# A change to a kernel

A Trainium2 kernel in raw Bass. Each change is traced through the code before it is run; then its result is given, and at the end why.

## The inputs

From the reference program:

~~~python
D_MODEL = 1024
BATCH = 1
SEQ = 512
DEPTH = 1
CHUNK = 64
Q_BLOCK = 128
TOKEN_BLOCK = 128
EPS = 1e-6
SB_HEADS = 8
SB_HEAD_DIM = 64
SB_WIDTH = SB_HEADS * SB_HEAD_DIM
MLA_HEADS = 8
MLA_NOPE_DIM = 64
MLA_ROPE_DIM = 32
MLA_QK_DIM = MLA_NOPE_DIM + MLA_ROPE_DIM
MLA_V_DIM = 64
MLA_Q_RANK = 384
MLA_KV_RANK = 256
MLA_WIDTH = MLA_HEADS * MLA_V_DIM
ROPE_THETA = 10000.0
MIX_WIDTH = SB_WIDTH + MLA_WIDTH
IN_SPLITS = (SB_WIDTH, 2 * SB_WIDTH, 3 * SB_WIDTH,
             3 * SB_WIDTH + MLA_Q_RANK,
             3 * SB_WIDTH + MLA_Q_RANK + MLA_KV_RANK)
IN_PROJ_WIDTH = 3 * SB_WIDTH + MLA_Q_RANK + MLA_KV_RANK + MLA_ROPE_DIM
PEER_HEADS = 8
PEER_N_KEYS = 128
PEER_N_EXPERTS = PEER_N_KEYS * PEER_N_KEYS
PEER_KEY_DIM = 256
PEER_HALF_DIM = PEER_KEY_DIM // 2
PEER_TOPK = 16
HEAD_DIM = 64
N_HEADS = D_MODEL // HEAD_DIM
ML_HEADS = N_HEADS // 4
FOX_HEADS = (N_HEADS - ML_HEADS) // 2
MOBA_HEADS = N_HEADS - ML_HEADS - FOX_HEADS
FOX_W = FOX_HEADS * HEAD_DIM
def setup_inputs(seed=0):
    out = dict(first_inputs(seed))
    for name, value in second_inputs(seed + 1).items():
        if name != "x":
            out[name + "_2"] = value
    return out
def setup_inputs(seed=0):
    import zlib
    import numpy as np
    out = dict(_drawn_inputs(seed))
    spreads = {}
    factors = {'attn_norm': 2.718,
     'cq_norm': 5.819,
     'ckv_norm': 3.772,
     'q_norm': 5.11,
     'k_norm': 5.144,
     'sb_out_norm': 5.322,
     'mla_out_norm': 5.332,
     'ffn_norm': 8.0,
     'peer_w_q': 5.248,
     'peer_sub_keys': 5.24,
     'peer_u': 5.77,
     'peer_v': 5.215,
     'b_ada_2': 7.261,
     'norm1_g_2': 8.0,
     'norm2_g_2': 22.819,
     'fox_f_bias_2': 25.389,
     'fox_q_g_2': 23.049,
     'fox_k_g_2': 25.532,
     'ml_conv_b_2': 64.0,
     'ml_i_bias_2': 64.0,
     'ml_f_bias_2': 43.493,
     'ml_h_g_2': 64.0,
     'moba_q_g_2': 24.601,
     'moba_k_g_2': 22.799,
     'ml_conv_w_2': 6.075}
    for name, (base, spread) in spreads.items():
        noise = np.random.default_rng([zlib.crc32(name.encode()), seed]).standard_normal(out[name].shape)
        drawn = base * np.exp(spread * noise) if base else spread * noise
        out[name] = __import__('jax').numpy.asarray(drawn.astype(out[name].dtype))
    for name, factor in factors.items():
        out[name] = (out[name] * factor).astype(out[name].dtype)
    return out
~~~

## The kernel

This version passes the check below. Parts that the changes do not touch are left out, as marked.

~~~python
from contextlib import ExitStack
import math
import numpy as np
import concourse.bass as bass
import concourse.mybir as mybir
F32 = mybir.dt.float32
F32R = mybir.dt.float32r
BF16 = mybir.dt.bfloat16
I32 = mybir.dt.int32
U32 = mybir.dt.uint32
ALU = mybir.AluOpType
ACT = mybir.ActivationFunctionType
AX = mybir.AxisListType.X
ds = bass.ds
P = 128
T = 512
TB = T // P
D = 1024
KD = D // P
EPS = 1e-6
MASKED = -1e30
SB_H, HD = 8, 64
SB_W = SB_H * HD
MLA_H, NOPE, ROPE, MLA_QK, MLA_V = 8, 64, 32, 96, 64
# ... lines 25 to 28 left out
PH, PK, PN, PD = 8, 16, 128, 128
# ... lines 30 to 43 left out
def program(nc, a, out):
    with ExitStack() as ctx:
# ... lines 46 to 50 left out
        def sem(name):
            return ctx.enter_context(nc.semaphore(name))
        psum = [ctx.enter_context(nc.psum_tensor(f"bank{i}", [P, 512], F32)) for i in range(2)]
        h_ps = ctx.enter_context(nc.psum_tensor("h_ps", [P, D], F32))
# ... lines 55 to 57 left out
        rows, rows_r = sb_twin("rows", [P, TB, D])
        hT, hT_r = sb_twin("hT", [P, KD, T])
        ident = sb("ident", [P, P])
# ... lines 61 to 76 left out
        stat = sb("stat", [P, 2, TB])
        rstd = sb("rstd", [P, 2, TB])
        ARENA = 38000
        arena_at = nc.sbuf_base
        arena = sb("arena", [P, ARENA])
# ... lines 82 to 94 left out
        at, place = 0, {}
# ... lines 96 to 102 left out
        def col(name, k):
            return vec[:, place[name][0] + k:place[name][0] + k + 1]
# ... lines 105 to 118 left out
        def counts_from_zero(sems):
            with nc.Block() as block:
                @block.gpsimd
                def _(pool):
                    for s in sems:
                        pool.sem_clear(s)
        norm_sems = [sem("norm_" + n) for n in ("squared", "mean_ready", "rstd_ready", "normed", "turned", "evacuated")]
        def norm_T(tag, src, segments, dst, dstT, gain_cols=None, shift_cols=None, gain_row=None,
                   ready=None, loads=None, scratch=None, pool_part=None, parts=None,
                   pe_first=None, dve_first=None, tbs=range(TB)):
# ... lines 129 to 136 left out
                    def _(sync):
                        loads(sync)
                if pool_part:
                    @block.gpsimd
                    def _(pool):
                        pool_part(pool)
# ... lines 143 to 211 left out
        attention_sems = [sem("att_" + n) for n in ("staged", "q_turned", "k_turned", "q_ready", "k_ready", "scores", "half",
                                           "ready_for_exp", "probs_ready", "probs_turned", "turned_out", "summed", "stored")]
        def attention(tag, kind, heads, K, scratch, stage, q_gain, k_gain, v, dst, mask, kbias=None,
                      decay=None, qk_T=None, loads=None):
# ... lines 216 to 239 left out
                    def _(sync):
                        loads(sync)
# ... lines 242 to 281 left out
                    def turn_probs(h, tb):
                        pe.wait_ge(probs_ready, TB * h + tb + 1 + AHEAD)
                        pe.wait_ge(turned_out, TB * h + tb + 1 + deep)
                        for j in range(tb + 1):
                            ins = nc.tensor.transpose(t_ps[tb % 2][:, j * P:(j + 1) * P],
                                                      probs[:, tb % 2, j * P:(j + 1) * P], ident[:, :])
                        ins.then_inc(turned, 1)
# ... lines 289 to 529 left out
        R = 6
        GT = 2 * P
        U_RING, V_RING, DIAG, Q_T, SC = 0, R * D, 2 * R * D, 2 * R * D + R * P, 2 * R * D + R * P + 2 * GT
        W_Q = SC + 2 * PH * 2 * PN
        KEYS_T = W_Q + KD * 2 * PD
        TK = KEYS_T + 2 * PH * PN
        PROJ_SB = TK + 1740
        Q_UP = PROJ_SB + TB * 3 * SB_W
# ... lines 538 to 549 left out
        ffn_gain = sb("ffn_gain", [P, D])
# ... lines 551 to 564 left out
        vec_loaded, vec_zeroed = sem("vec_loaded"), sem("vec_zeroed")
        pos_loaded, pos_float, pos_turned, gain_loaded = sem("pos_loaded"), sem("pos_float"), sem("pos_turned"), sem("gain_loaded")
        const_ready, vec_turned, vec_ready = sem("const_ready"), sem("vec_turned"), sem("vec_ready")
# ... lines 568 to 676 left out
            def _(act):
                act.wait_ge(angles, 2)
                nc.scalar.activation(sin[:, :, :].rearrange("p b j -> p (b j)"), ang[:, 3, :], ACT.Sin)
                nc.scalar.activation(cos[:, :, :].rearrange("p b j -> p (b j)"), ang[:, 4, :], ACT.Sin)
                act.wait_ge(vec_ready, 1)
                c0, n = place["c_2"]
                nc.scalar.activation(silu_c[:, :], vec[:, c0:c0 + n], ACT.Silu)
# ... lines 684 to 752 left out
            def _(act):
                for i, (c0, n) in enumerate(in_tiles):
                    for tb in range(TB):
                        act.wait_ge(in_summed, TB * i + tb + 1)
                        dst = proj_sb[:, tb, c0:c0 + n] if i < 4 else proj_lat[:, tb, c0 - CQ0:c0 - CQ0 + n]
                        nc.scalar.copy(dst, psum[(TB * i + tb) % 7][:, 0:n]).then_inc(in_copied, 1)
# ... lines 759 to 771 left out
        hT_flat = hT[:, :, :].rearrange("p k t -> p (k t)")
# ... lines 773 to 795 left out
            def _(sync):
                sync.dma_start(key_rows, a["peer_sub_keys"][0].rearrange("c h n d -> n (c h) d")).then_inc(keys_loaded, 16)
                for t in range(ADA_EARLY + 2, ADA_TILES):
                    load_ada(sync, t)
            @block.vector
            def _(dve):
                for t in range(ADA_EARLY, ADA_TILES):
                    ada_weigh(dve, t)
# ... lines 804 to 839 left out
            def _(pe):
                pe.wait_ge(keys_loaded, 16)
                for g in range(4):
                    for i in range(4):
                        ins = nc.tensor.transpose(psum[g][:, i * PN:(i + 1) * PN], key_rows[:, 4 * g + i, :], ident[:, :])
                    ins.then_inc(keys_turned, 1)
                for t in range(ADA_EARLY, ADA_TILES):
                    ada_turn(pe, t)
# ... lines 848 to 916 left out
        def after(engine, count, n):
            if n > 0:
# ... lines 919 to 925 stand in the diff
        def att_places(group, gap, offsets, sb_kT, mla_kT, sb_qT, mla_qT, s_ps, t_ps, o_ps, k_ps, q_ps, scratch, shared):
# ... lines 927 to 938 left out
        def due(p, slot, stage):
            at = slot - p.offsets[stage]
            u = at // p.gap
            return u + p.group * UNITS if at % p.gap == 0 and 0 <= u < UNITS else None
        def head_due(p, slot, lead):
            at = slot + lead
            n = at // (2 * p.gap)
            return n + p.group * UNITS // 2 if at % (2 * p.gap) == 0 and 0 <= n < UNITS // 2 else None
# ... lines 947 to 950 left out
        def turn_q(p, pe, head):
            kind, h, _, _, _ = head_bufs(p, head)
            K = MLA_QK if kind else HD
# ... lines 954 to 961 left out
        def turn_k(p, pe, head):
            kind, h, _, _, _ = head_bufs(p, head)
            K = MLA_QK if kind else HD
# ... lines 965 to 971 left out
        def copy_q(p, act, head):
            kind, h, n, qT, _ = head_bufs(p, head)
            K = MLA_QK if kind else HD
            act.wait_ge(pads_zeroed, p.group + 1)
            act.wait_ge(q_turned, head + 1)
            after(act, scored, 2 * (head - n) + 2)
            nc.scalar.activation(qT[0:K, :], p.q_ps[0:K, 0:GT], ACT.Copy,
                                 scale=gains[0:K, 0:1] if kind else float(HD) ** -0.5).then_inc(q_ready, 1)
        def copy_k(p, dve, head):
            kind, h, n, _, kT = head_bufs(p, head)
            K = MLA_QK if kind else HD
# ... lines 983 to 1049 left out
        def copy_probs(p, engine, copy, u):
            kind, h, tb, n = unit_of(p, u)
            engine.wait_ge(turned, u + 1)
            after(engine, summed, u)
            copy(p.probsT[:, 0:n], p.t_ps[:, 0:n]).then_inc(turned_out, 1)
# ... lines 1055 to 1064 left out
        def store_out(p, dve, u):
# ... lines 1066 to 1073 left out
            else:
                nc.vector.tensor_copy(rows[:, tb, h * HD:(h + 1) * HD], p.o_ps).then_inc(stored, 1)
        hT_of = [hT_flat[:, g * KD * GT:(g + 1) * KD * GT].rearrange("p (k t) -> p k t", t=GT) for g in range(2)]
        att_a = att_places(0, 2, (0, 1, 2, 3, 4, 5, 6, 7),
# ... lines 1078 to 1080 left out
        att_b = att_places(1, 4, (0, 1, 2, 3, 4, 5, 6, 7),
                           [view(Q_UP, 512)], [view(Q_UP + 512, 512)], [view(Q_UP + 1024, GT)], [view(Q_UP + 1280, GT)],
                           psum[4:5], psum[5], psum[7][:, GT:GT + HD], psum[5], psum[7], hT_flat[:, 2048:4096], True)
        w_o_all = a["w_o"][0].rearrange("(k p) n -> p k n", p=P)
# ... lines 1085 to 1143 stand in the diff
                @block.tensor
# ... lines 1145 to 1155 left out
                def _(dve):
# ... lines 1157 to 1162 left out
                    for tb in range(TB):
                        dve.wait_ge(summed, tb + 1)
                        for half in range(2):
                            c = slice(half * 512, (half + 1) * 512)
                            nc.vector.tensor_tensor(x[:, tb, c], x[:, tb, c], psum[4 * half + tb][:, :], ALU.add)
        o1_summed, o1_added = sem("o1_summed"), sem("o1_added")
        def o1_step(pe, g, banks, tb, k, w):
            for half in range(2):
                ins = nc.tensor.matmul(banks[half][:, :], hT_of[g][:, k, tb % 2 * P:(tb % 2 + 1) * P],
                                       w[:, half * 512:(half + 1) * 512], start=(k == 0), stop=(k == KD - 1))
            if k == KD - 1:
                ins.then_inc(o1_summed, 1)
        def o1_add(dve, banks, tb):
            dve.wait_ge(o1_summed, tb + 1)
            for half in range(2):
# ... lines 1178 to 1194 stand in the diff
            nc.vector.tensor_tensor(mod[:, :], ada_ps[:, 0:n], vec[:, c0:c0 + n], ALU.add)
            dve.drain()
            for i, (norm, scale0) in enumerate((("norm1_g_2", SC1), ("norm2_g_2", SC2))):
# ... lines 1198 to 1206 stand in the diff
        sc = view(SC, 2, PH, 2 * PN)
# ... lines 1208 to 1211 left out
        best, best_exp, best_neg, best_sum = (view(TK + 1216, PK), view(TK + 1232, PK), view(TK + 1248, 1),
                                              view(TK + 1249, 1))
        pos, pos_f2, ids = view(TK + 1250, 2, PK), view(TK + 1282, 2, PK), view(TK + 1314, 2, PK)
        iota16 = view(TK + 1346, PK)
        iota16_i = view(TK + 1362, PK).bitcast(I32)
# ... lines 1217 to 1223 left out
        STEPS = PH * TB
        AHEAD = 1
        iota_ready = sem("iota_ready")
        best_ready, exp_done, chosen = sem("best_ready"), sem("exp_done"), sem("chosen")
        u_in = [sem(f"u_in{i}") for i in range(R)]
        v_in = [sem(f"v_in{i}") for i in range(R)]
        u_used, v_used, pre_ready, gelu_ready = sem("u_used"), sem("v_used"), sem("pre_ready"), sem("gelu_ready")
# ... lines 1231 to 1237 stand in the diff
        B0 = 4
        BE = B0 + att_b.gap * UNITS + 4
# ... lines 1240 to 1246 left out
        def pe_count(n):
# ... lines 1248 to 1281 stand in the diff
        X2, Y2 = PROJ_SB + 7680, PROJ_SB + 10800
# ... lines 1283 to 1292 left out
        late = hT_flat[:, 2048:4096]
# ... lines 1294 to 1696 left out
        def block2_pe(pe, slot):
# ... lines 1698 to 1710 left out
            if 0 <= t < 10 and k == 0:
# ... lines 1712 to 1714 left out
                if t == 0:
# ... lines 1716 to 1722 stand in the diff
                    after(pe, in2_half, t)
# ... lines 1724 to 1764 left out
        def block2_act(act, slot):
# ... lines 1766 to 1790 left out
            if 0 <= t < 10 and k == 0:
                act.wait_ge(in2_summed, t + 1)
                if t < 8:
                    nc.scalar.copy(proj2_dst(0, t)[:, 1, :], in2_bank(t, 1)[:, 0:TILES_2[t][1]]).then_inc(in2_copied, 1)
# ... lines 1795 to 1800 left out
                place_w_g(act, 0)
# ... lines 1802 to 1808 stand in the diff
            if slot == R0 + 4:
# ... lines 1810 to 1833 left out
        def block2_dve(dve, slot):
# ... lines 1835 to 1837 left out
            if slot in (4, 5):
                b = slot - 4
                dve.wait_ge(b_rstd, 3)
                nc.vector.tensor_scalar(rows[:, b, :], x[:, b, :], rstd[:, 0, b:b + 1], None, ALU.mult).then_inc(b_normed, 1)
# ... lines 1842 to 1846 left out
                rms_scale(dve, 0, 0)
# ... lines 1848 to 1858 stand in the diff
# ... lines 1859 to 1902 left out
# ... lines 1903 to 1912 stand in the diff
                    sync.dma_start(w_o_b[i], w_o_all[:, k0:k1, :]).then_inc(w_o_b_loaded, 16)
                for Q in range(PH + 1, 2 * PH):
                    load_w_q(sync, Q)
                    if Q == PH + 2:
                        sync.wait_ge(o1_added, 4)
# ... lines 1918 to 1927 left out
                sync.wait_ge(v_used, pe_count(STEPS * PK - R))
                for i in range(2):
# ... lines 1930 to 1936 stand in the diff
                        out=ring[:, n % R, :], out_offset=None, in_=a[table][0],
                        in_offset=bass.IndirectOffsetOnAxis(ap=expert[:, s % TB, j:j + 1], axis=0),
                    ).then_inc(arrived[n % R], 16)
# ... lines 1940 to 1947 stand in the diff
                                           allow_small_or_imprecise_dtypes=True).then_inc(places_ready, 1)
                        if i < STEPS:
                            if j == 0:
                                pool.wait_ge(chosen, i + 1)
                            after(pool, u_used, i * PK + j - R + 1)
# ... lines 1953 to 1958 stand in the diff
                                else:
                                    pool.wait_ge(v_used, pe_count(last + 1))
                            gather("peer_v", v_ring, v_in, i - 1, j)
            @block.tensor
            def _(pe):
# ... lines 1964 to 1999 left out
# ... lines 2000 to 2006 stand in the diff
                                                  ident[:, :])
                    ins.then_inc(b_turned, 1)
                def turn_h(k):
                    if k == 0:
                        pe.wait_ge(b_normed, 6)
                        pe.wait_ge(o1_added, 4)
                    after(pe, b_copied, KD + k - 3)
                    for i, tb in enumerate(B_TBS):
# ... lines 2015 to 2040 stand in the diff
                    after(act, coef_ready, s)
                    nc.scalar.activation(gelu, pre[:, s % 2, :], ACT.Gelu).then_inc(gelu_ready, 1)
                    act.preload_act_table_set("natural_log_exp_and_others")
                def spread(s, j):
# ... lines 2045 to 2049 left out
                    nc.scalar.activation(diag[:, m % R, :], ident[:, :], ACT.Copy,
                                         scale=coef[:, s % 2, j:j + 1]).then_inc(diag_ready, 1)
                def in_background(slot):
# ... lines 2053 to 2077 left out
                    if slot in (N4_0, N4_0 + 1):
                        tb = 2 + slot - N4_0
                        act.wait_ge(o1_added, tb + 1)
                        nc.scalar.activation(rows[:, tb, :], x[:, tb, :], ACT.Square,
                                             accum_out=stat[:, 0, tb:tb + 1]).then_inc(b_squared, 1)
                    if slot == N4_0 + 2:
# ... lines 2084 to 2086 left out
                        nc.scalar.activation(rstd[:, 0, 2:4], stat[:, 0, 2:4], ACT.Exp, scale=-0.5).then_inc(b_rstd, 1)
                    if N4_0 + 5 <= slot < N4_0 + 5 + KD // 2:
# ... lines 2089 to 2125 stand in the diff
                            act.wait_ge(y_added, 3)
                            nc.scalar.activation(rows[:, 2, :], x[:, 2, :], ACT.Square, accum_out=stat[:, 0, 2:3]).then_inc(b_squared, 1)
                        if i * PK + j == N5_0 + 2:
                            act.wait_ge(b_mean, 5)
# ... lines 2130 to 2138 stand in the diff
                    nc.vector.max_index(at[:, 0:8], top[:, 0:8], values_in)
# ... lines 2140 to 2143 left out
                    nc.vector.max_index(at[:, 8:16], top[:, 8:16], rest)
                    dve.drain()
# ... lines 2146 to 2152 stand in the diff
                    nc.vector.tensor_tensor(cand, half_top[:, 0, :].unsqueeze(2).to_broadcast([P, PK, PK]),
# ... lines 2154 to 2157 left out
                    nc.vector.tensor_scalar(best_neg, best[:, 0:1], -1.0, None, ALU.mult).then_inc(best_ready, 1)
# ... lines 2159 to 2210 left out
                def in_background(slot):
# ... lines 2212 to 2236 left out
                    if slot in (N4_0 + 3, N4_0 + 4):
                        tb = 2 + slot - N4_0 - 3
# ... lines 2239 to 2250 stand in the diff
                        if i < STEPS:
# ... lines 2252 to 2257 left out
                            add_value(i - 1, j)
# ... lines 2259 to 2271 stand in the diff
                        if i * PK + j == N5_0 + 1:
# ... lines 2273 to 2299 left out
            def _(sync):
                for i in range(2, S0):
                    load_b(sync, i)
                for h in range(KT_SLOTS):
                    move_row(sync, h)
            @block.gpsimd
            def _(pool):
                nc.gpsimd.memset(gate_of[1].bias, 0.0)
                nc.gpsimd.memset(conv_q_of[1], 0.0).then_inc(conv_padded, 1)
                pool.drain()
                nc.gpsimd.iota(gate_of[1].bias[0:SM_H, :], [[1, T]], base=0, channel_multiplier=0,
                               allow_small_or_imprecise_dtypes=True).then_inc(places_ready, 1)
# ... lines 2312 to 2427 left out
            def _(sync):
                sync.dma_start(w_out_b[0][:, 0:3, :], w_out_all[:, 0:KFOX, :]).then_inc(w_out_loaded, 16)
                sync.dma_start(w_out_b[0][:, 3:6, :], w_out_all[:, KFOX + KML:KD, :]).then_inc(w_out_loaded, 16)
                sync.dma_start(w_out_b[1], w_out_all[:, KFOX:KFOX + KML, :]).then_inc(w_out_loaded, 16)
                sync.dma_start(ml_gain_b, a["ml_h_g_2"].to_broadcast([P, ML_W])).then_inc(ml_gain_loaded, 16)
                for h in range(KT_SLOTS, SM_H):
                    move_row(sync, h)
            @block.gpsimd
            def _(pool):
                nc.gpsimd.memset(qT_b[HD:HD + 1, :, :], 1.0).then_inc(ones_ready, 1)
# ... lines 2438 to 2452 left out
            def _(act):
                for slot in B_SLOTS:
                    if (u := due2(att2_b, slot, 3)) is not None:
                        exponents2(att2_b, act, u)
                    if (u := due2(att2_b, slot, 1)) is not None:
                        exp_decay2(att2_b, act, u)
                    if (h := head2_due(att2_b, slot, 2)) is not None:
                        copy_q2(att2_b, act, h)
# ... lines 2461 to 2520 left out
            def _(sync):
                for odd in range(2):
                    load_gu(sync, 0, odd)
# ... lines 2524 to 2563 left out
        FIRST, LAST = range(2), range(2 + LOOP * DN_SLOTS, KF)
# ... lines 2565 to 2731 left out
~~~

## The check

Each version is built for the chip and then run in the instruction-level simulator with its race detector on. The run must end, and the outputs must be finite and agree with the reference within bounds. A version can fail by a data race, a semaphore race, a deadlock, NaN or inf, wrong values, a read of memory that it has not written, or a refusal by the build. The simulator fills memory that was never written with NaN and refuses most reads of bytes that still belong to an earlier tile.

## Change 1, to the kernel above

~~~diff
--- before.py
+++ after.py
@@ -919,7 +919,8 @@
                 engine.wait_ge(count, n)
         (pads_zeroed, q_turned, k_turned, q_ready, k_ready, scored, logged, ready_for_exp, probs_ready, turned, turned_out,
          summed, stored) = attention_sems
-        counts_from_zero(attention_sems)
+        opening_sems = [vec_zeroed, const_ready, pos_float, pos_turned, vec_turned, vec_ready]
+        counts_from_zero(attention_sems + norm_sems + opening_sems)
         UNITS = 4 * SB_H
         class Att:
             pass
@@ -1085,59 +1086,53 @@
         w_o_a = [view(SC, 4, D), view(0, 4, D)]
         w_o_loaded = sem("w_o_loaded")
         A_SLOTS = range(-3, 2 * UNITS + 8)
-        with nc.Block() as block:
-            @block.sync
-            def _(sync):
-                for i in range(2):
-                    sync.dma_start(w_o_a[i], w_o_all[:, 4 * i:4 * i + 4, :]).then_inc(w_o_loaded, 16)
-            @block.gpsimd
-            def _(pool):
-                nc.gpsimd.memset(view(W_Q, 2048)[HD:, :], 0.0).then_inc(pads_zeroed, 1)
-            @block.tensor
-            def _(pe):
-                for slot in A_SLOTS:
-                    if (u := due(att_a, slot, 6)) is not None:
-                        sum_values(att_a, pe, u)
-                    if (u := due(att_a, slot, 4)) is not None:
-                        turn_probs(att_a, pe, u)
-                    if (u := due(att_a, slot, 0)) is not None:
-                        score(att_a, pe, u)
-                    if (head := head_due(att_a, slot, 3)) is not None:
-                        turn_q(att_a, pe, head)
-                        turn_k(att_a, pe, head)
-            @block.scalar
-            def _(act):
-                act.preload_act_table_set("natural_log_exp_and_others")
-                for slot in A_SLOTS:
-                    if (u := due(att_a, slot, 3)) is not None:
-                        exponents(att_a, act, u)
-                    if (u := due(att_a, slot, 1)) is not None:
-                        log_one_plus(att_a, act, u)
-                    if (head := head_due(att_a, slot, 2)) is not None:
-                        copy_q(att_a, act, head)
-            @block.vector
-            def _(dve):
-                for slot in A_SLOTS:
-                    if (u := due(att_a, slot, 7)) is not None:
-                        store_out(att_a, dve, u)
-                    if (u := due(att_a, slot, 5)) is not None:
-                        copy_probs(att_a, dve, nc.vector.tensor_copy, u)
-                    if (u := due(att_a, slot, 2)) is not None:
-                        before_exp(att_a, dve, u)
-                    if (head := head_due(att_a, slot, 2)) is not None:
-                        copy_k(att_a, dve, head)
-        A_TBS = range(0, 2)
-        w_q = view(W_Q, KD, 2 * PD)
+        def att_a_pe(pe):
+            for slot in A_SLOTS:
+                if (u := due(att_a, slot, 6)) is not None:
+                    sum_values(att_a, pe, u)
+                if (u := due(att_a, slot, 4)) is not None:
+                    turn_probs(att_a, pe, u)
+                if (u := due(att_a, slot, 0)) is not None:
+                    score(att_a, pe, u)
+                if (head := head_due(att_a, slot, 3)) is not None:
+                    turn_q(att_a, pe, head)
+                    turn_k(att_a, pe, head)
+        def att_a_act(act):
+            for slot in A_SLOTS:
+                if (u := due(att_a, slot, 3)) is not None:
+                    exponents(att_a, act, u)
+                if (u := due(att_a, slot, 1)) is not None:
+                    log_one_plus(att_a, act, u)
+                if (head := head_due(att_a, slot, 2)) is not None:
+                    copy_q(att_a, act, head)
+        def att_a_dve(dve):
+            for slot in A_SLOTS:
+                if (u := due(att_a, slot, 7)) is not None:
+                    store_out(att_a, dve, u)
+                if (u := due(att_a, slot, 5)) is not None:
+                    copy_probs(att_a, dve, nc.vector.tensor_copy, u)
+                if (u := due(att_a, slot, 2)) is not None:
+                    before_exp(att_a, dve, u)
+                if (head := head_due(att_a, slot, 2)) is not None:
+                    copy_k(att_a, dve, head)
+        EARLY = 3
+        w_q_of = [view(V_RING + Q * KD * 2 * PD, KD, 2 * PD) if Q < EARLY else view(W_Q, KD, 2 * PD) for Q in range(2 * PH)]
+        w_q_early = sem("w_q_early")
         w_q_loaded, q_summed, q_copied = sem("w_q_loaded"), sem("q_summed"), sem("q_copied")
         sc_summed, sc_copied = sem("sc_summed"), sem("sc_copied")
         w_q_all = a["peer_w_q"][0].rearrange("(k p) n -> p k n", p=P)
+        def query_at(Q, late=False):
+            return (3 if late else 0) if Q == 0 else Q + (Q >= EARLY)
         def load_w_q(sync, Q):
-            h = Q % PH
-            after(sync, q_summed, 2 * Q)
-            sync.dma_start(w_q, w_q_all[:, :, h * 2 * PD:(h + 1) * 2 * PD]).then_inc(w_q_loaded, 16)
-        norm_T("n3_", rows, [(0, SB_W), (SB_W, MLA_H * MLA_V)], rows, hT_of[0], gain_cols=lambda k: col("sb_out_norm", k),
-               loads=lambda sync: load_w_q(sync, 0), scratch=hT_flat[:, 2048:4096].rearrange("p (b d) -> p b d", d=D),
-               tbs=A_TBS)
+            src = w_q_all[:, :, Q % PH * 2 * PD:(Q % PH + 1) * 2 * PD]
+            if Q < EARLY:
+                sync.dma_start(w_q_of[Q], src).then_inc(w_q_early, 16)
+                return
+            if Q == EARLY:
+                sync.wait_ge(stored, UNITS)
+            else:
+                sync.wait_ge(q_summed, 2 * query_at(Q - 1) + 2)
+            sync.dma_start(w_q_of[Q], src).then_inc(w_q_loaded, 16)
         def out_projection(tag, w, w_parts, order, loaded, gate_row=None):
             split_w, summed = sem(tag + "split"), sem(tag + "summed")
             with nc.Block() as block:
@@ -1178,17 +1173,6 @@
                 c = slice(half * 512, (half + 1) * 512)
                 ins = nc.vector.tensor_tensor(x[:, tb, c], x[:, tb, c], banks[half][:, :], ALU.add)
             ins.then_inc(o1_added, 1)
-        with nc.Block() as block:
-            @block.tensor
-            def _(pe):
-                pe.wait_ge(w_o_loaded, 32)
-                for tb in A_TBS:
-                    for k in range(KD):
-                        o1_step(pe, 0, psum[2 * tb:2 * tb + 2], tb, k, w_o_a[k // 4][:, k % 4, :])
-            @block.vector
-            def _(dve):
-                for tb in A_TBS:
-                    o1_add(dve, psum[2 * tb:2 * tb + 2], tb)
         def add_bias(dve):
             dve.wait_ge(ada_turned, ADA_TILES)
             c0, n = place["b_ada_2"]
@@ -1198,9 +1182,6 @@
                 c0, n = place[norm]
                 nc.vector.scalar_tensor_tensor(out=mod_gain[:, i * KD:(i + 1) * KD], in0=mod[:, scale0:scale0 + KD],
                                                scalar=1.0, in1=vec[:, c0:c0 + n], op0=ALU.add, op1=ALU.mult)
-        norm_T("n4_", x, [(0, D)], rows, hT_of[0], gain_row=ffn_gain, tbs=A_TBS,
-               dve_first=add_bias,
-               pool_part=lambda pool: nc.gpsimd.memset(view(Q_UP, 1536)[HD:, :], 0.0).then_inc(pads_zeroed, 1))
         u_ring, v_ring = view(U_RING, R, D), view(V_RING, R, D)
         diag = view(DIAG, R, P)
         q_T = view(Q_T, 2, GT)
@@ -1231,7 +1212,6 @@
         coef_ready, diag_ready, y_added = sem("coef_ready"), sem("diag_ready"), sem("y_added")
         v_taken, h_placed = sem("v_taken"), sem("h_placed")
         b_squared, b_mean, b_rstd, b_normed, b_turned, b_copied = norm_sems
-        counts_from_zero(norm_sems)
         w_o_b = [view(PROJ_SB, 6, D), view(K_FULL, 2, D)]
         w_o_b_loaded = sem("w_o_b_loaded")
         B_TBS = range(2, 4)
@@ -1248,34 +1228,52 @@
             return n - dve_count(n)
         qs_ps = psum[6]
         def query_due(i):
-            if i < PH - 3:
-                return [(i + 3, 1)]
-            return [(i - 11 + PH, 8 if i == 11 else 1)] if 0 <= i - 11 < PH else []
-        def query(pe, Q, c):
-            pe.wait_ge(w_q_loaded, 16 * Q + 16)
-            after(pe, sc_copied, Q)
+            if i == 0:
+                return [(query_at(2), 1), (query_at(0, True), 8)]
+            if i < PH - 2:
+                return [(query_at(i + 2), 1)]
+            return [(query_at(i - 11 + PH), 8 if i == 11 else 1)] if 0 <= i - 11 < PH else []
+        def query_of(n):
+            if n in (query_at(0), query_at(0, True)):
+                return 0, slice(0, P) if n == 0 else slice(P, GT)
+            return (n if n < EARLY else n - 1), slice(0, GT)
+        def query(pe, n, c):
+            Q, t = query_of(n)
+            if Q < EARLY:
+                pe.wait_ge(w_q_early, 16 * EARLY)
+                pe.wait_ge(open_copied, KD + (2 if n == 0 else 4))
+            else:
+                pe.wait_ge(w_q_loaded, 16 * (Q - EARLY) + 16)
+            after(pe, sc_copied, n)
             if Q == PH and c == 0:
                 pe.wait_ge(b_copied, 2 * KD)
             for k in range(KD):
-                ins = nc.tensor.matmul(qs_ps[:, c * GT:(c + 1) * GT], w_q[:, k, c * PD:(c + 1) * PD],
-                                       hT_of[Q // PH][:, k, :], start=(k == 0), stop=(k == KD - 1))
+                ins = nc.tensor.matmul(qs_ps[:, c * GT + t.start:c * GT + t.stop], w_q_of[Q][:, k, c * PD:(c + 1) * PD],
+                                       hT_of[Q // PH][:, k, t], start=(k == 0), stop=(k == KD - 1))
             ins.then_inc(q_summed, 1)
-        def copy_query(act, Q):
-            act.wait_ge(q_summed, 2 * Q + 2)
-            after(act, sc_summed, Q)
-            nc.scalar.copy(q_T.rearrange("p c t -> p (c t)"), qs_ps[:, :]).then_inc(q_copied, 1)
-        def half_scores(pe, Q):
-            pe.wait_ge(q_copied, Q + 1)
-            for i in range(2):
+        def copy_query(act, n):
+            Q, t = query_of(n)
+            act.wait_ge(q_summed, 2 * n + 2)
+            after(act, sc_summed, n)
+            nc.scalar.copy(q_T[:, :, t], qs_ps[:, :].rearrange("p (c t) -> p c t", t=GT)[:, :, t]).then_inc(q_copied, 1)
+        def half_scores(pe, n):
+            Q, t = query_of(n)
+            pe.wait_ge(q_copied, n + 1)
+            for i in range(t.start // P, t.stop // P):
                 for c in range(2):
                     ins = nc.tensor.matmul(qs_ps[:, (2 * i + c) * PN:(2 * i + c + 1) * PN], q_T[:, c, i * P:(i + 1) * P],
                                            keysT[:, Q % PH + c * PH, :], start=True, stop=True)
             ins.then_inc(sc_summed, 1)
-        def copy_scores(act, Q):
-            act.wait_ge(sc_summed, Q + 1)
+        def copy_scores(act, n):
+            Q, t = query_of(n)
+            act.wait_ge(sc_summed, n + 1)
             if Q >= PH:
                 act.wait_ge(chosen, Q + 1)
-            nc.scalar.copy(sc[:, :, Q % PH, :], qs_ps[:, :].rearrange("p (i n) -> p i n", i=2)).then_inc(sc_copied, 1)
+            i = slice(t.start // P, t.stop // P)
+            nc.scalar.copy(sc[:, i, Q % PH, :],
+                           qs_ps[:, :].rearrange("p (i n) -> p i n", i=2)[:, i, :]).then_inc(sc_copied, 1)
+        def choice_slot(i):
+            return 5 if i == 0 else 0
         C0 = 17 * PK + 3
         SM_QK = 2 * SM_W
         NG = 36
@@ -1716,7 +1714,7 @@
                     pe.wait_ge(b_copied, 3 * KD)
                 after(pe, in2_copied, min(t - 1, 8) if t < 8 else 8)
                 if t == 9:
-                    pe.wait_ge(sc_copied, 2 * PH)
+                    pe.wait_ge(sc_copied, 2 * PH + 1)
             if 0 <= t < 8:
                 n, b = TILES_2[t][1], k // 4
                 if k == 4:
@@ -1802,7 +1800,7 @@
             if slot == I0 + 6 * KD + 2:
                 place_w_g(act, 6)
             if slot == R0:
-                act.wait_ge(q_summed, 4 * PH)
+                act.wait_ge(q_summed, 4 * PH + 2)
                 rms_square(act, 0, 0)
             if slot == R0 + 2:
                 rms_square(act, 0, 1)
@@ -1848,11 +1846,11 @@
             if slot == R0 + 6:
                 rms_scale(dve, 0, 1)
             if slot == I0 + 6:
-                dve.wait_ge(sc_summed, 2 * PH)
+                dve.wait_ge(sc_summed, 2 * PH + 1)
                 nc.vector.memset(w_g_a, 0.0).then_inc(gates_zeroed, 1)
             if slot == I0 + 7 * KD:
-                dve.wait_ge(sc_copied, 2 * PH)
-                dve.wait_ge(sc_summed, 2 * PH)
+                dve.wait_ge(sc_copied, 2 * PH + 1)
+                dve.wait_ge(sc_summed, 2 * PH + 1)
                 nc.vector.memset(conv_q_of[0], 0.0).then_inc(conv_padded, 1)
                 nc.vector.memset(conv_in_of[0][:, :, 0:CONV - 1], 0.0).then_inc(gates_zeroed, 1)
             if slot == G0:
@@ -1903,10 +1901,131 @@
         def count_b(i):
             return loaded_by[i % 2] + 16 * (i // 2 + 1)
         assert C0 + O2_0 + 2 * KD + 4 <= (STEPS + 1) * PK
+        def share_exp(act, s):
+            act.wait_ge(best_ready, s + 1)
+            nc.scalar.activation(best_exp, best, ACT.Exp, bias=best_neg, accum_out=best_sum).then_inc(exp_done, 1)
+        def place_h(act, tb):
+            after(act, u_used, tb * PH * PK)
+            if tb >= 2:
+                act.wait_ge(b_normed, tb + 4)
+            for half in range(2):
+                c = slice(half * 512, (half + 1) * 512)
+                ins = nc.scalar.copy(h_ps[:, c], rows[:, tb, c])
+            ins.then_inc(h_placed, 1)
+        open_squared, open_mean, open_rstd, open_normed, open_turned, open_copied = opening_sems
+        n3_junk = hT_flat[:, 2048:4096].rearrange("p (b d) -> p b d", d=D)
+        HALVES = (slice(0, 512), slice(512, D))
+        def turn_block(pe, tb):
+            pe.wait_ge(open_normed, 4 + tb + 1)
+            for q in range(2):
+                for j in range(4):
+                    k = 4 * q + j
+                    ins = nc.tensor.transpose(psum[4 + q][:, j * P:(j + 1) * P], rows[:, tb, k * P:(k + 1) * P], ident[:, :])
+                ins.then_inc(open_turned, 1)
+        def copy_block(act, tb):
+            for q in range(2):
+                act.wait_ge(open_turned, KD + 2 * tb + q + 1)
+                nc.scalar.copy(hT_of[0][:, 4 * q:4 * q + 4, tb * P:(tb + 1) * P],
+                               psum[4 + q][:, :].rearrange("p (k t) -> p k t", t=P)).then_inc(open_copied, 1)
+        def opening_pe(pe):
+            for k in range(KD + 3):
+                if k < KD:
+                    if k % 4 == 0:
+                        pe.wait_ge(open_normed, 2 * (k // 4) + 2)
+                    after(pe, open_copied, k - 2)
+                    for i in range(2):
+                        ins = nc.tensor.transpose(psum[4 + k % 3][:, i * P:(i + 1) * P], rows[:, i, k * P:(k + 1) * P],
+                                                  ident[:, :])
+                    ins.then_inc(open_turned, 1)
+                if k == 3:
+                    pe.wait_ge(w_o_loaded, 32)
+                if k >= 3:
+                    pe.wait_ge(open_copied, k - 2)
+                    o1_step(pe, 0, psum[2:4], 0, k - 3, w_o_a[(k - 3) // 4][:, (k - 3) % 4, :])
+            for k in range(KD):
+                if k == 3:
+                    turn_block(pe, 0)
+                if k == 4:
+                    for c in range(2):
+                        query(pe, 0, c)
+                    half_scores(pe, 0)
+                o1_step(pe, 0, psum[0:2], 1, k, w_o_a[k // 4][:, k % 4, :])
+            turn_block(pe, 1)
+            for c in range(2):
+                query(pe, 1, c)
+            half_scores(pe, 1)
+        def opening_act(act):
+            act.wait_ge(stored, UNITS)
+            for s, c in enumerate(HALVES):
+                nc.scalar.activation(n3_junk[:, 1, c], rows[:, 1, c], ACT.Square,
+                                     accum_out=stat[:, s, 1:2]).then_inc(open_squared, 1)
+            act.wait_ge(open_mean, 2)
+            nc.scalar.activation(stat[:, :, 0:2], stat[:, :, 0:2], ACT.Ln)
+            act.drain()
+            nc.scalar.activation(rstd[:, :, 0:2], stat[:, :, 0:2], ACT.Exp, scale=-0.5).then_inc(open_rstd, 1)
+            for k in range(KD):
+                act.wait_ge(open_turned, k + 1)
+                nc.scalar.activation(hT_of[0][:, k, :], psum[4 + k % 3][:, 0:GT], ACT.Copy,
+                                     scale=col("sb_out_norm", k)).then_inc(open_copied, 1)
+            def root(tb):
+                act.wait_ge(open_mean, 2 + tb + 1)
+                nc.scalar.activation(stat[:, 0, tb:tb + 1], stat[:, 0, tb:tb + 1], ACT.Ln)
+                act.drain()
+                nc.scalar.activation(rstd[:, 0, tb:tb + 1], stat[:, 0, tb:tb + 1], ACT.Exp, scale=-0.5).then_inc(open_rstd, 1)
+            root(0)
+            copy_block(act, 0)
+            act.wait_ge(o1_added, 1)
+            place_h(act, 0)
+            copy_query(act, 0)
+            copy_scores(act, 0)
+            share_exp(act, 0)
+            act.wait_ge(o1_added, 2)
+            nc.scalar.activation(rows[:, 1, :], x[:, 1, :], ACT.Square, accum_out=stat[:, 0, 1:2]).then_inc(open_squared, 1)
+            root(1)
+            copy_block(act, 1)
+            copy_query(act, 1)
+            copy_scores(act, 1)
+        def opening_dve(dve, choose):
+            dve.drain()
+            for s, c in enumerate(HALVES):
+                nc.vector.scalar_tensor_tensor(out=n3_junk[:, 0, c], in0=rows[:, 0, c], scalar=1.0, in1=rows[:, 0, c],
+                                               op0=ALU.mult, op1=ALU.mult, accum_out=stat[:, s, 0:1])
+            dve.drain()
+            dve.wait_ge(open_squared, 2)
+            for s in range(2):
+                nc.vector.tensor_scalar(stat[:, s, 0:2], stat[:, s, 0:2], 1.0 / SB_W, EPS, ALU.mult,
+                                        ALU.add).then_inc(open_mean, 1)
+            dve.wait_ge(open_rstd, 1)
+            for s, c in enumerate(HALVES):
+                for tb in range(2):
+                    nc.vector.tensor_scalar(rows[:, tb, c], rows[:, tb, c], rstd[:, s, tb:tb + 1], None,
+                                            ALU.mult).then_inc(open_normed, 1)
+            add_bias(dve)
+            def mean(tb):
+                nc.vector.tensor_scalar(stat[:, 0, tb:tb + 1], stat[:, 0, tb:tb + 1], 1.0 / D, EPS, ALU.mult,
+                                        ALU.add).then_inc(open_mean, 1)
+            def scale(tb):
+                dve.wait_ge(open_rstd, 1 + tb + 1)
+                nc.vector.scalar_tensor_tensor(out=rows[:, tb, :], in0=x[:, tb, :], scalar=rstd[:, 0, tb:tb + 1],
+                                               in1=ffn_gain[:, :], op0=ALU.mult, op1=ALU.mult).then_inc(open_normed, 1)
+            o1_add(dve, psum[2:4], 0)
+            dve.drain()
+            nc.vector.scalar_tensor_tensor(out=rows[:, 0, :], in0=x[:, 0, :], scalar=1.0, in1=x[:, 0, :], op0=ALU.mult,
+                                           op1=ALU.mult, accum_out=stat[:, 0, 0:1])
+            dve.drain()
+            mean(0)
+            scale(0)
+            choose(0)
+            o1_add(dve, psum[0:2], 1)
+            dve.wait_ge(open_squared, 2 + 1)
+            mean(1)
+            scale(1)
         with nc.Block() as block:
             @block.sync
             def _(sync):
-                for Q in range(1, PH + 1):
+                for i in range(2):
+                    sync.dma_start(w_o_a[i], w_o_all[:, 4 * i:4 * i + 4, :]).then_inc(w_o_loaded, 16)
+                for Q in range(PH + 1):
                     load_w_q(sync, Q)
                 sync.wait_ge(stored, 2 * UNITS)
                 for i, (k0, k1) in enumerate(((0, 6), (6, 8))):
@@ -1930,7 +2049,13 @@
                     load_b(sync, i)
             @block.gpsimd
             def _(pool):
+                nc.gpsimd.memset(view(W_Q, 2048)[HD:, :], 0.0).then_inc(pads_zeroed, 1)
+                pool.drain()
                 nc.gpsimd.iota(iota16_i, [[1, PK]], base=0, channel_multiplier=0).then_inc(iota_ready, 1)
+                pool.drain()
+                pool.wait_ge(q_turned, UNITS // 2)
+                nc.gpsimd.memset(view(Q_UP, 1536)[HD:, :], 0.0).then_inc(pads_zeroed, 1)
+                pool.drain()
                 def gather(table, ring, arrived, s, j):
                     n = s * PK + j
                     nc.gpsimd.indirect_dma_start(
@@ -1940,8 +2065,8 @@
                 for i in range(STEPS + 1):
                     for j in range(PK):
                         if i == 2 * PH + 5 and j == 0:
-                            pool.wait_ge(q_copied, 2 * PH)
-                            pool.wait_ge(sc_summed, 2 * PH)
+                            pool.wait_ge(q_copied, 2 * PH + 1)
+                            pool.wait_ge(sc_summed, 2 * PH + 1)
                             nc.gpsimd.memset(gate_of[0].bias, 0.0)
                             pool.drain()
                             nc.gpsimd.iota(gate_of[0].bias[0:SM_H, :], [[1, GT]], base=0, channel_multiplier=0,
@@ -1953,6 +2078,8 @@
                             gather("peer_u", u_ring, u_in, i, j)
                         if i >= 1:
                             last = (i - 1) * PK + j - R
+                            if last == -R:
+                                pool.wait_ge(q_summed, 2 * query_at(0, True) + 2)
                             if last >= 0:
                                 if on_dve(last):
                                     pool.wait_ge(v_taken, dve_count(last + 1))
@@ -2000,7 +2127,7 @@
                 def turn_mixed(k):
                     if k == 0:
                         pe.wait_ge(b_normed, 4)
-                        pe.wait_ge(sc_copied, PH)
+                        pe.wait_ge(sc_copied, PH + 1)
                     after(pe, b_copied, k - 3)
                     for i, tb in enumerate(B_TBS):
                         ins = nc.tensor.transpose(psum[4 + k % 4][:, i * P:(i + 1) * P], rows[:, tb, k * P:(k + 1) * P],
@@ -2015,26 +2142,21 @@
                         ins = nc.tensor.transpose(psum[4 + k % 4][:, i * P:(i + 1) * P], rows[:, tb, k * P:(k + 1) * P],
                                                   ident[:, :])
                     ins.then_inc(b_turned, 1)
-                for Q in range(3):
-                    for c in range(2):
-                        query(pe, Q, c)
-                    half_scores(pe, Q)
+                att_a_pe(pe)
+                opening_pe(pe)
                 for i in range(STEPS + 1):
                     for j in range(PK):
                         in_background(i * PK + j - B0)
                         block2_pe(pe, i * PK + j - C0)
                         if i >= 1 and j not in DVE_J:
                             values(i - 1, j)
-                        for Q, j0 in query_due(i):
+                        for n, j0 in query_due(i):
                             if j in (j0, j0 + 3):
-                                query(pe, Q, (j - j0) // 3)
+                                query(pe, n, (j - j0) // 3)
                             if j == j0 + 5:
-                                half_scores(pe, Q)
+                                half_scores(pe, n)
             @block.scalar
             def _(act):
-                def share_exp(s):
-                    act.wait_ge(best_ready, s + 1)
-                    nc.scalar.activation(best_exp, best, ACT.Exp, bias=best_neg, accum_out=best_sum).then_inc(exp_done, 1)
                 def gelus(s):
                     act.preload_act_table_set("gelu_and_others")
                     act.wait_ge(pre_ready, s + 1)
@@ -2089,37 +2211,25 @@
                         for k in range(2 * (slot - N4_0 - 5), 2 * (slot - N4_0 - 5) + 2):
                             act.wait_ge(b_turned, KD + k + 1)
                             nc.scalar.copy(hT_of[1][:, k, :], psum[4 + k % 4][:, 0:GT]).then_inc(b_copied, 1)
-                def place_h(tb):
-                    after(act, u_used, tb * PH * PK)
-                    if tb >= 2:
-                        act.wait_ge(b_normed, tb + 4)
-                    for half in range(2):
-                        c = slice(half * 512, (half + 1) * 512)
-                        ins = nc.scalar.copy(h_ps[:, c], rows[:, tb, c])
-                    ins.then_inc(h_placed, 1)
                 act.preload_act_table_set("natural_log_exp_and_others")
-                place_h(0)
-                for Q in range(3):
-                    copy_query(act, Q)
-                    copy_scores(act, Q)
-                    if Q < AHEAD:
-                        share_exp(Q)
+                att_a_act(act)
+                opening_act(act)
                 for i in range(STEPS + 1):
                     for j in range(PK):
                         if i % PH == 0 and j == 0 and 1 <= i // PH < TB:
-                            place_h(i // PH)
+                            place_h(act, i // PH)
                         if i >= 1:
                             if j == 0:
                                 gelus(i - 1)
                             if j not in DVE_J:
                                 spread(i - 1, j)
-                        if i + AHEAD < STEPS and j == 5:
-                            share_exp(i + AHEAD)
-                        for Q, j0 in query_due(i):
+                        if i + AHEAD < STEPS and j == choice_slot(i) + 5:
+                            share_exp(act, i + AHEAD)
+                        for n, j0 in query_due(i):
                             if j == j0 + 4:
-                                copy_query(act, Q)
+                                copy_query(act, n)
                             if j == j0 + 6:
-                                copy_scores(act, Q)
+                                copy_scores(act, n)
                         in_background(i * PK + j - B0)
                         block2_act(act, i * PK + j - C0)
                         if i * PK + j == N5_0:
@@ -2130,9 +2240,6 @@
                             n5_act(act, 2)
             @block.vector
             def _(dve):
-                dve.wait_ge(iota_ready, 1)
-                nc.vector.tensor_copy(iota16, iota16_i)
-                dve.drain()
                 def top16(values_in, rest, top, at):
                     nc.vector.max(top[:, 0:8], values_in)
                     dve.drain()
@@ -2146,7 +2253,7 @@
                 def choose_half(s, c):
                     tb, h = s // PH, s % PH
                     if c == 0:
-                        dve.wait_ge(sc_copied, tb // 2 * PH + h + 1)
+                        dve.wait_ge(sc_copied, query_at(tb // 2 * PH + h, tb == 1) + 1)
                     top16(sc[:, tb % 2, h, c * PN:(c + 1) * PN], left, half_top[:, c, :], half_at_u[:, c, :])
                 def choose_pairs(s):
                     nc.vector.tensor_copy(half_at, half_at_u)
@@ -2239,12 +2346,16 @@
                         dve.wait_ge(b_rstd, 2)
                         nc.vector.scalar_tensor_tensor(out=rows[:, tb, :], in0=x[:, tb, :], scalar=rstd[:, 0, tb:tb + 1],
                                                        in1=ffn_gain[:, :], op0=ALU.mult, op1=ALU.mult).then_inc(b_normed, 1)
-                for s in range(AHEAD):
+                def choose(s):
                     for c in range(2):
                         choose_half(s, c)
                     choose_pairs(s)
                     choose_places(s)
                     choose_experts(s)
+                dve.wait_ge(iota_ready, 1)
+                nc.vector.tensor_copy(iota16, iota16_i)
+                att_a_dve(dve)
+                opening_dve(dve, choose)
                 for i in range(STEPS + 1):
                     s = i + AHEAD
                     for j in range(PK):
@@ -2259,13 +2370,14 @@
                         if i >= PH + 1 and i % PH == 1 and j == 0:
                             add(i // PH - 1)
                         if s < STEPS:
-                            if j in (0, 2):
-                                choose_half(s, j // 2)
-                            if j == 4:
+                            m = j - choice_slot(i)
+                            if m in (0, 2):
+                                choose_half(s, m // 2)
+                            if m == 4:
                                 choose_pairs(s)
-                            if j == 6:
+                            if m == 6:
                                 choose_places(s)
-                            if j == 8:
+                            if m == 8:
                                 choose_experts(s)
                         in_background(i * PK + j - B0)
                         block2_dve(dve, i * PK + j - C0)
~~~

### Trace

1. Hunks in order.
- 919: `opening_sems` names six semaphores of earlier blocks. They and `norm_sems` are cleared together with the attention ones, and the later clear of `norm_sems` goes.
- 1085: the att_a block becomes three functions. `w_q_of` puts Q=0..2 in the V_RING range, with `w_q_early`. `query_at` and a new `load_w_q` appear. The n3 norm goes.
- 1178, 1198: the o1 block for token blocks 0 and 1 and the n4 norm go.
- 1248: queries are renumbered 0..16, with Q=0 split into two halves.
- 1716 to 1858: totals over queries grow by one (two for `q_summed`).
- 1903: `opening_pe`, `opening_act` and `opening_dve` are added. They touch, among others, rows, hT, stat, rstd, psum 0..6, h_ps, w_o_a and sc.
- 1930 to 1953: Pool takes both pad memsets, and the first `peer_v` gather gets a wait on `q_summed`.
- 2000 to 2259: each engine runs att_a, the opening, then the old loop. `choice_slot(0)` is 5.

2. Query numbering. `query_at` gives 0,1,2 for Q=0..2, 3 for the late half of Q=0, and Q+1 from Q=3, so Q=15 is 16. PE issues 0 and 1 in the opening, then `query_due(0)` = (2,1),(3,8), i=1..5 give 4..8, and i=11..18 give 9..16. That is 17 queries, so `sc_copied` ends at 17 = 2*PH+1 and `q_summed` at 34 = 4*PH+2. The changed constants match. `turn_mixed` waits for 9 = PH+1, the count through Q=7.

3. Do the choices see their scores? s=0 waits for 1, s=1 for 2, s=8 for `query_at(0, True)+1` = 4, and s=9 for 2. The late copy writes `sc[:, 1:2, 0, :]`, which is what tb=1 reads. For Q=8 the copy waits for chosen 9, the last reader of h=0. These orders hold.

4. i=0 on the three engines. Act runs copy_query(2) at j=5, copy_scores(2) at j=7, `share_exp(1)` at j=10, and query 3 at j=12 and 14. DVE runs choose_half(1) at j=5 and 7 and pairs at j=9, needing `sc_copied` 2, met in the opening. No cycle shows.

5. w_q space. Q=2 ends at 6144+3*2048 = 12288, and V_RING runs over 6144..12288, an exact fit. Loading Q=3 into W_Q waits for `stored` 32, behind the att_a reads of the padded buffers. Q=4 waits for `q_summed` 2*4+2 = 10, the sum of Q=3 (n=4). The first v gather would overwrite Q=0..2; it waits for `q_summed` 8, which is n=0..3, all the early queries. That ring is covered. Whether att_a itself uses V_RING or the TK range is in left-out lines.

6. Opening PSUM. The turns use psum[4+k%3], each reuse behind `open_copied` k-2; the last o1 step of tb=0 (k loop 10) waits for `open_copied` 8, so all turns are evacuated. o1 of tb=0 uses psum[2:4] and that of tb=1 psum[0:2]. `place_h(act, 0)` waits for `o1_added` 1; if h_ps is psum 2 and 3, as eight banks suggest, that covers it. turn_block(0) reuses banks 4 and 5 after those copies. turn_block(1) waits for `open_normed` 6, which follows `open_rstd` 3, issued by Act after copy_block(0). query(0) writes bank 6, whose k=5 turn is copied. half_scores(0) waits for `q_copied` 1, and query(1) waits for `sc_copied` 1.

7. Counts. `open_squared` is 2 then 3; `open_mean` 2,3,4; `open_rstd` 1,2,3; `open_normed` 4,5,6; `open_turned` 8,10,12; `open_copied` 8,10,12. Each wait matches one engine's increments. `w_q_early` collects three DMAs but is only waited at 48, the full total.

8. rows, stat and rstd. scale(0) rewrites rows[:,0] after o1_add(0), whose `o1_summed` 1 follows all eight turns of rows. The Square into rows[:,1] waits for `o1_added` 2. DVE's accumulator outputs are followed by `dve.drain()`, and Ln to Exp on Act has `act.drain()`. Those close.

9. Pool memset of Q_UP waits for `q_turned` 16, all att_a heads' turns of q, before B's copy_q waits for `pads_zeroed` 2. Other uses of that range are in unseen lines.

10. Now w_o_a, formerly read in a block of its own that ended before any gather. `w_o_a[0]` = view(SC,4,D) coincides with sc (4096 words). The first write of sc is copy_scores(0), behind `sc_summed` 1. PE issues query(0) at `k == 4` of tb=1, after steps k=0..3, and those are the last reads of w_o_a[0]. PE matmuls complete in order, so sc is safe.

11. `w_o_a[1]` = view(0,4,D) covers words 0..4095, and `u_ring` is view(U_RING,R,D) with U_RING=0, words 0..6143. What orders the first u gathers after the last reads of w_o_a[1]? The readers are `o1_step(pe, 0, psum[0:2], 1, k, ...)` for k=4..7, issued after half_scores(0). The writer is `gather("peer_u", u_ring, u_in, 0, j)`, with n=0..3 filling exactly those four rows.

12. Waits before that gather: `pool.wait_ge(q_turned, 16)`, `pool.wait_ge(chosen, 1)`, and `after(pool, u_used, j-5)`, which is no wait for j=0..5. The wait on `q_summed` 8 stands only before the v gather at i=1. So the order must come from chosen 1.

13. chosen 1 comes from DVE's `choose(0)`. It needs `sc_copied` 1 (Act after `sc_summed` 1) and perhaps `exp_done` 1 from `share_exp(act, 0)`. Act before that has waited for `o1_added` 1, which is tb=0. The latest PE event in this chain is half_scores(0), before k=4..7 of tb=1. The event that would cover them, `o1_summed` 2, is awaited by `o1_add(dve, psum[0:2], 1)`, called after `choose(0)`. Act's wait for `o1_added` 2 also stands after share_exp(0).

14. So PE reading w_o_a[1][:, 0..3, :] and the DMA writing u_ring[0..3] are unordered. In time the choice is long and the matmuls probably finish first, so values may be right; the printed semaphores still give no edge. The middle of choose_experts is left out, but its old form needed no wait on o1.

15. Remaining: `add_bias` reads ada_ps after att_a as before, though its bank is unseen. The i=0 gather of `expert` follows chosen. `query_at(0)` reads hT_of[0] t 0..127 behind `open_copied` 10.

16. Forecast: the new overlap of `peer_u` gathers with the second o1 projection's weights is the fault met first, as a data race on arena words 0..4095. The doubt is an unseen wait inside the choice, or a detector lenient about time. Everything else traced closes or lies in left-out lines.

Verdict before the run: it fails with a data race (chance of passing: 22 in 100).

### Result

The version failed with a data race.

~~~text
RaceCondition: Single-core race (core 0)
WRITE(arena) without proper synchronization with prior op READ(arena) which is PE instruction #1028, but this WRITE is only synchronized with PE instructions through #1027. The current op is SDMA packets on SWDGE queue 0 (qPoolDynamic) engines 0,1,2,3,4,5,6,7,8,9,10,11,12,13,14,15 (#0 on engine 0).
Prior Instruction I-6502 :  PE Matmult out=[dt.float32@bank0_set:[[512, 128], [1, 512]]] in=[dt.float32@arena_set:[[38000, 128], [1, 512]], dt.float32@hT_set+1152:[[4096, 128], [1, 128]]] start_tensor_calc=False stop_tensor_calc=False tile_size=(128, 128) tile_position=(0, 0) 
Current Instruction I-1819 :  PL DMACopy out=[dt.float32@arena_set:[[38000, 128], [1, 1024]]] in=[dt.float32@in_peer_u_set:[[1024, 16384], [1, 1024]], dt.int32@arena_set+23250:[[38000, 128], [1, 1]], R[Pool_last_index_1817]] queue=qPoolDynamic mode=Copy oob_is_err=True cce_op=AluOpType.bypass single_packet=False ant_dge_precooked=False  update:S[u_in0]+=16
~~~

## Trying a fix

Steps 11 to 14 found this. PE #1028 reads arena word 0 and hT+1152, the k=4, tb=1 step of `w_o_a[1]`; I-1819 is the n=0 `peer_u` gather. Pool needs `o1_summed` 2 before it, which covers every remaining read of `w_o_a[1]`, hence all four ring rows.

~~~diff
--- before.py
+++ after.py
@@ -2074,4 +2074,6 @@
                         if i < STEPS:
                             if j == 0:
+                                if i == 0:
+                                    pool.wait_ge(o1_summed, 2)
                                 pool.wait_ge(chosen, i + 1)
                             after(pool, u_used, i * PK + j - R + 1)
~~~

The increment to `o1_summed` 2 sits on the k=7 matmul of tb=1, so the first gather and all later ones follow the last read of `w_o_a[1]`. Nothing PE needs before that matmul comes from a gather, so no cycle forms, and the increments to 3 and 4 follow on PE. The remaining risk is a second fault that the early stop hid, such as a use of the TK range by att_a in left-out lines. Chance of passing: 77 in 100.

The patched version passed the check.

The run confirms that the awaited edge removes the race, and that no fault it hid fails this check, the att_a use of the TK range included; the patched version was not run on a chip. The patch cures the fault. It gives up the overlap of the first gathers with the last of these matmuls, rows 4 and 5 included, which lie outside `w_o_a[1]`. By the code, issuing query(0) and half_scores(0) after k=7 would also mend it.

## Why change 1 failed

A DMA may overwrite bytes that another engine reads only when its issuing queue has waited, directly or through a chain, on an event at or after the last read. In the kernel before the change, the o1 matmuls of these two token blocks stood in a block of their own, which ended before any gather.

The change removed the end of that block and put no wait in its place between the k=4..7 reads of tb=1 and the first gathers. The Trainium skill's architecture overview calls unsynchronised access by independent engines a real hazard, so a chip could give wrong values; this was not tried on one.

The trace in hindsight. The forecast was right. Steps 11 to 13 decided it, and they hold: the overlap of `u_ring` with `w_o_a[1]`, and a chain whose "latest PE event" is half_scores(0). Step 13 rested on a left-out part of the choice, and the message settles that no hidden wait there covers k=4. Step 14's "the matmuls probably finish first" is a guess about time, not run. Step 16's doubt about a lenient detector is settled. Step 6 guessed the banks of `h_ps`, and steps 5 and 9 left arena uses in unseen lines; the failing message does not test them, while the patched version, which keeps those lines, ran clean in the simulator.

To carry over. When separate blocks are merged and a DMA writes bytes that another engine read in an earlier block, follow the semaphore chain of the first such write back to the reader's queue, and check that no read of those bytes is issued after the event that the chain ends on.
